# A change to a kernel

A Trainium2 kernel in raw Bass. Each change is traced through the code before it is run; then its result is given, and at the end why.

## The inputs

From the reference program:

~~~python
D_MODEL = 1024
BATCH = 1
SEQ = 256
DEPTH = 2
DEC_BATCH = 8
DEC_SEQ = 16
PAST_LEN = 512
CHUNK = 64
QBLK = 128
N_MIXERS = 2
N_MLA = (DEPTH + 1) // 2
N_RET = DEPTH // 2
MLA_HEADS = D_MODEL // 128
QK_NOPE = 128
QK_ROPE = 64
V_HEAD = 128
Q_LORA = 3 * D_MODEL // 8
KV_LORA = D_MODEL // 4
MLA_SCALE = (QK_NOPE + QK_ROPE) ** -0.5
RET_HEADS = 4
RET_DK = D_MODEL // RET_HEADS
RET_DV = 2 * D_MODEL // RET_HEADS
FFN_DIM = 256 * ((8 * D_MODEL // 3 + 255) // 256)
EPS = 1e-6
ROPE_THETA = 10000.0
kernel_name = 'mla_retention_macaron_stream_step'
_drawn_inputs = setup_inputs
def setup_inputs(seed: int = 0) -> dict:
    key = jax.random.key(seed)
    ks = iter(jax.random.split(key, 40))
    D, F = D_MODEL, FFN_DIM
    def nrm(shape, scale=1.0):
        return jax.random.normal(next(ks), shape, jnp.float32) * scale
    def gain(shape):
        return 1.0 + 0.01 * jax.random.normal(next(ks), shape, jnp.float32)
    return {
        'x_prompt': nrm((BATCH, SEQ, D)),
        'x_sample': nrm((DEC_BATCH, DEC_SEQ, D)),
        'cache_ckv': nrm((N_MLA, DEC_BATCH, PAST_LEN, KV_LORA)),
        'cache_kpe': nrm((N_MLA, DEC_BATCH, PAST_LEN, QK_ROPE)),
        'state_ret': nrm((N_RET, DEC_BATCH, RET_HEADS, RET_DK, RET_DV)),
        'norm_ffn1': gain((DEPTH, D)),
        'w_ffn1_gate': nrm((DEPTH, D, F), D ** -0.5),
        'w_ffn1_up': nrm((DEPTH, D, F), D ** -0.5),
        'w_ffn1_down': nrm((DEPTH, F, D), F ** -0.5),
        'norm_mix': gain((DEPTH, D)),
        'w_dq': nrm((N_MLA, D, Q_LORA), D ** -0.5),
        'q_norm': gain((N_MLA, Q_LORA)),
        'w_uq': nrm((N_MLA, Q_LORA, MLA_HEADS * (QK_NOPE + QK_ROPE)), Q_LORA ** -0.5),
        'w_dkv': nrm((N_MLA, D, KV_LORA + QK_ROPE), D ** -0.5),
        'kv_norm': gain((N_MLA, KV_LORA)),
        'w_uk': nrm((N_MLA, KV_LORA, MLA_HEADS, QK_NOPE), KV_LORA ** -0.5),
        'w_uv': nrm((N_MLA, KV_LORA, MLA_HEADS, V_HEAD), KV_LORA ** -0.5),
        'w_o_mla': nrm((N_MLA, MLA_HEADS * V_HEAD, D), (MLA_HEADS * V_HEAD) ** -0.5),
        'w_ret_in': nrm((N_RET, D, 2 * RET_HEADS * RET_DK + 2 * RET_HEADS * RET_DV), D ** -0.5),
        'ret_gn': gain((N_RET, RET_HEADS * RET_DV)),
        'w_ret_out': nrm((N_RET, RET_HEADS * RET_DV, D), (RET_HEADS * RET_DV) ** -0.5),
        'norm_ffn2': gain((DEPTH, D)),
        'w_ffn2_gate': nrm((DEPTH, D, F), D ** -0.5),
        'w_ffn2_up': nrm((DEPTH, D, F), D ** -0.5),
        'w_ffn2_down': nrm((DEPTH, F, D), F ** -0.5),
        'norm_final': gain((D,)),
    }
def setup_inputs(seed=0):
    import zlib
    import numpy as np
    out = dict(_drawn_inputs(seed))
    spreads = {}
    factors = {'norm_ffn1': 6.905,
     'norm_mix': 3.635,
     'q_norm': 8.0,
     'kv_norm': 5.83,
     'ret_gn': 64.0,
     'norm_ffn2': 21.911,
     'norm_final': 31.365}
    for name, (base, spread) in spreads.items():
        noise = np.random.default_rng([zlib.crc32(name.encode()), seed]).standard_normal(out[name].shape)
        drawn = base * np.exp(spread * noise) if base else spread * noise
        out[name] = jnp.asarray(drawn.astype(out[name].dtype))
    for name, factor in factors.items():
        out[name] = (out[name] * factor).astype(out[name].dtype)
    return out
~~~

## The kernel

This version passes the check below. Parts that the changes do not touch are left out, as marked.

~~~python
from contextlib import ExitStack
import concourse.bass as bass
import numpy as np
from concourse import mybir
from concourse.alu_op_type import AluOpType as ALU
F32 = mybir.dt.float32
F32R = mybir.dt.float32r
ACT = mybir.ActivationFunctionType
AX = mybir.AxisListType
P = 128
D_MODEL, SEQ, DEPTH, DEC_BATCH, DEC_SEQ, PAST_LEN = 1024, 256, 2, 8, 16, 512
CHUNK, QBLK = 64, 128
MLA_HEADS, NOPE, ROPE, Q_LORA, KV_LORA = D_MODEL // 128, 128, 64, 3 * D_MODEL // 8, D_MODEL // 4
MLA_SCALE = (NOPE + ROPE) ** -0.5
RET_HEADS = 4
RET_DK, RET_DV = D_MODEL // RET_HEADS, 2 * D_MODEL // RET_HEADS
FFN_DIM = 256 * ((8 * D_MODEL // 3 + 255) // 256)
EPS = 1e-6
ROPE_THETA = 10000.0
T = SEQ + DEC_BATCH * DEC_SEQ
TT = T // P
KD = D_MODEL // P
KF = FFN_DIM // P
KQ = Q_LORA // P
KV = KV_LORA // P
SLOT = 2 * KD * P
UQ = 2 * (NOPE + ROPE)
HALF = KF // 2
GAINS = [("norm_ffn1", 0), ("norm_mix", 0), ("norm_ffn2", 0), ("norm_ffn1", 1), ("norm_mix", 1), ("norm_ffn2", 1),
         ("norm_final", None), ("q_norm", 0), ("kv_norm", 0), ("ret_gn", 0)]
FINAL_GAIN = 3 * DEPTH * KD
Q_GAIN = FINAL_GAIN + KD
KV_GAIN = Q_GAIN + KQ
# ... lines 34 to 40 stand in the diff
        def sb(name, shape, dt=F32, where=ctx):
            return where.enter_context(nc.sbuf_tensor(name, shape, dt))
        def tile(t, i, n=T):
            flat = t[:, :, :].rearrange("p k n -> p (k n)")
            return flat[:, i * n:(i + 1) * n] if isinstance(i, int) else flat[:, bass.ds(i * n, n)]
        def gain(i):
            return gains[:, i:i + 1] if isinstance(i, int) else gains[:, bass.ds(i, 1)]
        sems = {}
        def sem(name):
            if name not in sems:
                sems[name] = ctx.enter_context(nc.semaphore(name))
            return sems[name]
        X = sb("X", [P, KD, T])
        XH = sb("XH", [P, KD, T], F32R)
        XL = sb("XL", [P, KD, T], F32R)
        RAW = sb("RAW", [P, 2, SLOT])
        WH = sb("WH", [P, 2, SLOT], F32R)
        WL = sb("WL", [P, 2, SLOT], F32R)
        gains = sb("gains", [P, NG])
        ident = sb("ident", [P, P])
        ones = sb("ones", [P, P])
        rsb = sb("rsb", [P, T + TT])
# ... lines 63 to 68 stand in the diff
            AH = sb("AH", [P, KF, T], F32R, r)
            AL = sb("AL", [P, KF, T], F32R, r)
# ... lines 71 to 83 stand in the diff
            if not (isinstance(c, int) and c < 2):
                sp.wait_ge(lo_done, c - 1)
            for (lo, hi), src in pieces:
                dst = RAW[:, s, lo:hi].rearrange("p (k n) -> p k n", n=src.shape[2])
                sp.dma_start(dst, src).then_inc(raw_in[s], 16)
        def cuts(s, width):
            if width != KQ * UQ:
# ... lines 91 to 95 left out
        def split_hi(act, c, s, turn, width):
            act.wait_ge(raw_in[s], 32 * turn + 32)
            if not (isinstance(c, int) and c < 2):
                act.wait_ge(multiplied, c - 1)
            for dst, src in cuts(s, width):
                ins = act.activation(dst(WH), src, ACT.Copy)
            ins.then_inc(hi_done, 1)
        def split_lo(dve, c, s, width):
            dve.wait_ge(hi_done, c + 1)
            for dst, src in cuts(s, width):
                ins = dve.tensor_tensor(dst(WL), src, dst(WH).bitcast(F32), ALU.subtract)
            ins.then_inc(lo_done, 1)
        def product(pe, ps, w, k, xh, xl, first, last):
            wh, wl = w(WH, k), w(WL, k)
            pe.matmul(ps, wh, xh, start=first, stop=False)
            pe.matmul(ps, wh, xl, start=False, stop=False)
            return pe.matmul(ps, wl, xh, start=False, stop=last)
        def norm_tile_act(act, s, m, g, base=0, xh=XH):
            act.wait_ge(sem(f"x_ready{s}"), m + (base + 1))
            act.activation(tile(xh, m), tile(X, m), ACT.Copy, scale=g).then_inc(sem("xh"), 1)
        def norm_tile_dve(dve, s, m, g, xh=XH, xl=XL):
# ... lines 117 to 126 stand in the diff
                pool.wait_ge(sem("sq"), m + (KD - 1) * s)
                pool.tensor_tensor(acc[:, :], acc[:, :], sq[:, 0, :], ALU.add).then_inc(sem("acc"), 1)
        def square_act(act, s, m):
            if m >= 3:
                act.wait_ge(sem("acc"), KD * s + m - 1)
            act.activation(sq[:, m % 2, :] if m else acc[:, :], X[:, m, :], ACT.Square).then_inc(sem("sq" if m else "acc"), 1)
        def norm_adds_pool(pool, s):
            for m in range(1, KD):
                pool.wait_ge(sem("sq"), (KD - 1) * s + m)
                pool.wait_ge(sem("acc"), KD * s + m)
                pool.tensor_tensor(acc[:, :], acc[:, :], sq[:, m % 2, :], ALU.add).then_inc(sem("acc"), 1)
        def norm_sum_pe(pe, s, columns=slice(0, T + TT)):
            pe.wait_ge(sem("acc"), KD * (s + 1))
            for t in range(TT):
                mm = pe.matmul(norm_ps[:, T + t:T + t + 1], acc[:, t * P:(t + 1) * P], ones[:, 0:1], start=True, stop=True)
            if columns.start < T:
                mm = pe.matmul(norm_ps[:, 0:T], ones[:, :], acc[:, :], start=True, stop=True)
            mm.then_inc(sem("sum_done"), 1)
        def norm_root_dve(dve, s, columns=slice(0, T + TT)):
            dve.wait_ge(sem("sum_done"), s + 1)
            dve.tensor_scalar(var[:, columns], norm_ps[:, columns], 1.0 / D_MODEL, EPS, ALU.mult, ALU.add)\
               .then_inc(sem("var_done"), 1)
            dve.wait_ge(sem("var_done"), 2 * s + 1)
            dve.reciprocal(var[:, columns], var[:, columns]).then_inc(sem("var_done"), 1)
# ... lines 151 to 227 stand in the diff
                self.next_widths = next_widths
                self.n0 = f * KF
                self.gate_done, self.scaled = sem("gate_done"), sem("gate_scaled")
                self.silu_done, self.act_done = sem("silu_done"), sem("act_done")
                self.ah_done, self.al_done, self.silu_scaled = sem("ah_done"), sem("al_done"), sem("silu_scaled")
                self.x_ready = sem(f"x_ready{s + 1}")
            def slot(self, c):
                return c % 2
            def load_gate(self, sp, i, j):
                cols = bass.ds((2 * i + j) * P, P)
# ... lines 238 to 244 stand in the diff
                with sp.Fori(0, KD) as m:
                    for j in (0, 1):
                        c = self.c1 + j + 2 * m
                        k0, k1 = j * HALF, j * HALF + HALF // 2
                        cols = bass.ds(m * P, P)
# ... lines 250 to 262 stand in the diff
                                return W[:, s, at:at + P]
                            if first and j == 0 and part == 0:
                                for k in range(KD):
                                    pe.wait_ge(sem("xh"), KD * self.s + k + 1)
                                    pe.matmul(ps[:, 0:T], w(WH, k), self.xh[:, k, :], start=(k == 0), stop=False)
                                for k in range(KD):
                                    pe.matmul(ps[:, 0:T], w(WL, k), self.xh[:, k, :], start=False, stop=False)
                                for k in range(KD):
                                    pe.wait_ge(sem("xl"), KD * self.s + k + 1)
# ... lines 272 to 285 stand in the diff
                        for j in (0, 1):
                            s = (self.c1 + j) % 2
                            pe.wait_ge(lo_done, self.c1 + j + 2 * mm_ + 4 * i + 1)
                            if j == 0 and not first:
                                pe.wait_ge(self.x_ready, 2 * i + (mm_ - 1))
                            def w(W, k):
                                return W[:, s, k * P:(k + 1) * P]
                            for k in range(HALF):
                                kk = j * HALF + k
                                if first and mm_ == 0:
                                    pe.wait_ge(self.al_done, self.n0 + kk + 1)
# ... lines 297 to 304 stand in the diff
            def act(self, act):
                def gate_pair(i, widths):
                    for j in (0, 1):
                        n = 2 * i + j
                        act.wait_ge(self.scaled, n + (self.n0 + 1))
                        act.activation(si[:, j, :], gs[:, j, :], ACT.Silu).then_inc(self.silu_done, 1)
# ... lines 311 to 317 stand in the diff
                    if width:
                        split_hi(act, self.c1 + 2 + j + 2 * m, (self.c1 + j) % 2, (self.c1 + j) // 2 + 1 + m, width)
# ... lines 320 to 332 stand in the diff
                    split(m, 1, HALF * P)
                    normalise(m)
                split(KD - 1, 0, self.next_widths[0])
                normalise(KD - 1)
                split(KD - 1, 1, self.next_widths[1])
                norm_root_act(act, self.s + 1)
            def dve(self, dve):
                def gate_pair(i, widths):
                    for j in (0, 1):
                        n, c = 2 * i + j, self.c0 + j + 2 * i
                        dve.wait_ge(self.gate_done, n + (self.n0 + 1))
                        if isinstance(i, int) and i == 0 and j == 0:
                            dve.wait_ge(sem("rs"), self.s + 1)
                        dve.tensor_tensor(gs[:, j, :], gate_ps[j][:, 0:T], rsb[:, 0:T], ALU.mult).then_inc(self.scaled, 1)
                        dve.wait_ge(self.silu_scaled, n + (self.n0 + 1))
                        dve.wait_ge(multiplied, c + 1)
                        dve.tensor_tensor(au[:, j, :], up_ps[j][:, 0:T], si[:, j, :], ALU.mult).then_inc(self.act_done, 1)
                        split_lo(dve, c + 2, (self.c0 + j) % 2, widths[j])
# ... lines 351 to 357 stand in the diff
                    c = self.c1 + 2 * m
                    if widths[0]:
                        split_lo(dve, c + 2, self.c1 % 2, widths[0])
                    dve.wait_ge(multiplied, c + 2)
                    return c
                def down_pair(i, widths):
                    for q in (0, 1):
                        m = 2 * i + q
                        c = down(m, widths[q])
                        dve.scalar_tensor_tensor(tile(X, m), down_ps[q][:, 0:T], 0.5, tile(X, m), ALU.mult, ALU.add)\
                           .then_inc(self.x_ready, 1)
                        last = isinstance(m, int) and m == KD - 1
# ... lines 370 to 377 left out
                    down_pair(i, (w, w))
                down_pair(KD // 2 - 1, (w, self.next_widths))
                if not self.last:
                    norm_root_dve(dve, self.s + 1)
            def pool(self, pool):
                pool.wait_ge(sem("rs"), self.s + 1)
                with pool.Fori(0, KF // 2) as i:
# ... lines 385 to 426 stand in the diff
        HQ = MLA_HEADS * DEC_SEQ
        PAST, NEW = slice(0, PAST_LEN), slice(PAST_LEN, PAST_LEN + P)
        LR = KV_LORA + ROPE
        HP = PAST_LEN // 2
        KW = HP + DEC_SEQ
        CACHE_ORDER = tuple(range(0, NC, 2)) + tuple(range(1, NC, 2))
        MASK_ROW = (ROPE, ROPE + 32)
# ... lines 434 to 475 left out
        class Mla:
# ... lines 477 to 487 left out
            def sp(self, sp):
# ... lines 489 to 492 left out
                first, second = (0, KD * P), (KD * P, 2 * KD * P)
# ... lines 494 to 502 left out
                sp.dma_start(wuk[:, :, :], a["w_uk"][0].rearrange("(k p) h n -> p k (h n)", p=P)).then_inc(sem("wuk_in"), 16)
                sp.dma_start(wuv[:, :, :], a["w_uv"][0].rearrange("(k p) h n -> p k (h n)", p=P)).then_inc(sem("wuv_in"), 16)
# ... lines 505 to 508 left out
            def sp_attention(self, sp):
                sp.wait_ge(multiplied, self.c0 + 7)
                sp.wait_ge(sem("m_rope"), 3 + 3 * 4)
                for b in range(DEC_BATCH):
                    if b == NCB:
                        for t in range(TT):
                            sp.wait_ge(sem("m_tok"), t + 1)
                            for o, n, lo, hi in (("ckv", KV_LORA, 0, KV_LORA), ("kpe", ROPE, KV_LORA, LR)):
                                if t < SEQ // P:
                                    dst = out[f"new_{o}_prompt"][0, 0, t * P:(t + 1) * P, :]
                                else:
                                    dst = out[f"new_{o}_sample"][0].rearrange("b s d -> (b s) d")
                                sp.dma_start(dst, tok[:, t, lo:hi]).then_inc(sem("stored"), 16)
# ... lines 522 to 524 left out
                                 a["cache_ckv"][0, b].rearrange("(p k) d -> p k d", k=NC)).then_inc(sem(f"cc_in{b % NCB}"), 16)
                    sp.dma_start(cp[:, b % NCB, :, :],
                                 a["cache_kpe"][0, b].rearrange("(p k) d -> p k d", k=NC)).then_inc(sem(f"cc_in{b % NCB}"), 16)
            def pe(self, pe):
                c0 = self.c0
                def projection(q, k_tiles, xh, xl, at, ready, before_last=None):
                    s = (c0 + q) % 2
                    pe.wait_ge(lo_done, c0 + q + 1)
                    banks = (gate_ps[q % 2], up_ps[q % 2])
                    for part, ps in enumerate(banks):
# ... lines 535 to 540 left out
                                pe.wait_ge(sem("xl"), KD * self.s + k + 1)
                            mm = product(pe, ps[:, 0:T], w, k, xh[:, k, :], xl[:, k, :], k == 0, k == k_tiles - 1)
                        mm.then_inc(multiplied if part else sem("m_part0"), 1)
# ... lines 544 to 547 left out
                def q_sum():
                    pe.wait_ge(sem("m_acc_q"), KQ)
                    pe.matmul(norm_ps[:, 0:T], ones[:, :], acc_q[:, :], start=True, stop=True).then_inc(sem("m_ssq"), 1)
                pe.wait_ge(sem("m_proj"), 2)
                projection(2, KD, XH, XL, two, False, q_sum)
                for g in range(4):
                    q, s = 3 + g, (c0 + 3 + g) % 2
                    pe.wait_ge(lo_done, c0 + q + 1)
                    for part in range(3):
# ... lines 557 to 561 left out
                        if part == 1 and g == 0:
                            pe.wait_ge(sem("m_acc_kv"), KV)
                            pe.wait_ge(sem("m_var_q"), 1)
                            pe.matmul(norm_ps[:, 0:T], ones[:, :], acc_kv[:, :], start=True, stop=True).then_inc(sem("m_sskv"), 1)
# ... lines 566 to 569 left out
                        mm.then_inc(multiplied if part == 2 else sem("m_part0"), 1)
                self.pe_prompt(pe)
                self.pe_sample(pe)
                for g in range(KD // 2):
                    q = 7 + g
                    pe.wait_ge(lo_done, c0 + q + 1)
                    s = (c0 + q) % 2
                    if g >= 2:
                        pe.wait_ge(sem(f"x_ready{self.s + 1}"), 2 * g - 2)
                    for part, ps in enumerate((gate_ps[g % 2], up_ps[g % 2])):
                        def w(W, k):
                            return two(W[:, s, :], part, k)
                        for k in range(KD):
                            if g == 0 and part == 0:
                                pe.wait_ge(sem("m_ol"), MLA_HEADS + k // 4 + 1)
                            mm = product(pe, ps[:, 0:T], w, k, XH[:, k, :], XL[:, k, :], k == 0, k == KD - 1)
                        mm.then_inc(multiplied if part else sem("m_o_part0"), 1)
            def proj_before(self, g, part):
                if g == 0:
                    return (3, 4, 1)[part]
                if g == 1:
# ... lines 591 to 596 stand in the diff
                    pe.wait_ge(sem("m_proj"), taken)
                    for e in range(2):
                        for t in range(KV):
                            h = 2 * i + e
                            mm = pe.transpose(ps[:, (e * KV + t) * P:(e * KV + t + 1) * P],
                                              wuk[:, t, h * P:(h + 1) * P], ident[:, :])
                    mm.then_inc(sem("m_wukT"), 1)
# ... lines 604 to 606 left out
                for i, ps in enumerate((down_ps[0], down_ps[1], norm_ps, misc_ps)):
                    kt_, half = i // 2, i % 2
# ... lines 609 to 612 left out
                for t in range(TT):
# ... lines 614 to 621 left out
                    pe.transpose(ps[:, KV_LORA:KV_LORA + P], kpT[:, t * P:(t + 1) * P], ident[:, :]).then_inc(sem("m_tok_turned"), 1)
# ... lines 623 to 631 left out
                def scores(h):
# ... lines 633 to 638 left out
                    at = 0
# ... lines 640 to 654 left out
                def mix(h):
# ... lines 656 to 661 left out
                    at = 0
# ... lines 663 to 776 left out
            def act(self, act):
# ... lines 778 to 824 left out
                for i in range(MLA_HEADS + 3):
# ... lines 826 to 847 left out
                    if 0 <= h < MLA_HEADS:
# ... lines 849 to 851 left out
                        at = 0
                        for blk in range(NP):
                            n = (blk + 1) * QBLK
                            act.activation(pr[:, h % 2, at:at + n], up_ps[h % 2][:, at:at + n], ACT.Exp,
                                           bias=stat[:, h % 2, 2 + blk:3 + blk], scale=MLA_SCALE,
# ... lines 857 to 884 left out
                act.wait_ge(sem("stored"), 16 * 2 * TT)
# ... lines 886 to 896 left out
            def dve(self, dve):
                c0 = self.c0
                dve.wait_ge(sem("rs"), self.s + 1)
# ... lines 900 to 927 left out
                for g in range(4):
                    q = 3 + g
                    for part in range(3):
# ... lines 931 to 934 left out
                        dst = qn[:, 2 * g + part, :] if part < 2 else pe_raw[:, :]
# ... lines 936 to 958 left out
                for i in range(MLA_HEADS + 3):
# ... lines 960 to 967 left out
                    if 0 <= h < MLA_HEADS:
                        dve.wait_ge(sem("m_scores"), h + 1)
                        at = 0
# ... lines 971 to 981 left out
                        at = 0
# ... lines 983 to 1021 left out
                            dve.wait_ge(sem("stored"), 16 * 2 * TT)
# ... lines 1023 to 1028 left out
            def pool(self, pool):
                pool.wait_ge(multiplied, self.c0)
                pool.wait_ge(sem("acc"), KD * (self.s + 1))
                pool.memset(qp[ROPE:P, :, :], 0.0).then_inc(sem("m_mask"), 1)
                pool.memset(kpT[ROPE:P, :], 0.0).then_inc(sem("m_mask"), 1)
                for blk in range(NP):
                    row, q0 = MASK_ROW[blk], blk * QBLK
# ... lines 1036 to 1084 left out
        HV, E, D = RET_DV, RET_DV // P, RET_DK // P
# ... lines 1086 to 1114 left out
        class Retention:
# ... lines 1116 to 1215 left out
                            pe.wait_ge(sem("xl"), KD * self.s + k + 1)
# ... lines 1217 to 1219 left out
            def pe_head(self, pe, h):
                c = self.c0 + self.PER * h
                def slot(q):
                    return (self.c0 + q) % 2
                def values(j):
                    q, rows = 2 + j, KD // 2
                    pe.wait_ge(lo_done, c + (q + 1))
                    for t, ps in enumerate(self.V_BANKS):
                        for k in range(rows):
                            wh, wl = WH[:, slot(q), k * HV:(k + 1) * HV], WL[:, slot(q), k * HV:(k + 1) * HV]
                            xh, xl = (W[:, rows * j + k, t * P:(t + 1) * P] for W in (XH, XL))
# ... lines 1231 to 1242 left out
                for t, ps in enumerate(self.TURNED_K):
                    for d in range(D):
                        at = (t % 2 * D + d) * P
# ... lines 1246 to 1402 left out
                dve.wait_ge(sem("rs"), self.s + 1)
# ... lines 1404 to 1530 left out
        whole, half = (SLOT, SLOT), (0, 0)
# ... lines 1532 to 1536 left out
        def _(sp):
# ... lines 1538 to 1544 left out
            sp.wait_ge(sem("stored"), 16 * STORES)
        @block.gpsimd
        def _(pool):
# ... lines 1548 to 1551 left out
        def _(act):
# ... lines 1553 to 1557 left out
        def _(dve):
# ... lines 1559 to 1563 left out
        def _(pe):
# ... lines 1565 to 1568 left out
def constants():
# ... lines 1570 to 1578 left out
    scale = RET_DK ** -0.5
# ... lines 1580 to 1582 left out
    for g in lg:
        prompt = np.where(i >= p, np.exp(g * np.maximum(i - p, 0)), 0.0) * scale
        mine = (p // DEC_SEQ == j // DEC_SEQ) & (j % DEC_SEQ >= s)
        sample = np.where(mine, np.exp(g * np.maximum(j % DEC_SEQ - s, 0)), 0.0) * scale
        xi = np.broadcast_to(np.exp(g * (j % DEC_SEQ + 1)), (P, P))
        z = np.exp(g * (DEC_SEQ - 1 - s)) * scale
        even = p // DEC_SEQ % 2 == 0
        zeta = [np.exp(g * (SEQ - 1 - p)) * scale, np.exp(g * (SEQ - 1 - P - p)) * scale, z * even, z * ~even,
                np.full((P, 1), np.exp(g * DEC_SEQ)), np.zeros((P, 3))]
# ... lines 1592 to 1614 stand in the diff
~~~

## The check

Each version is built for the chip and then run in the instruction-level simulator with its race detector on. The run must end, and the outputs must be finite and agree with the reference within bounds. A version can fail by a data race, a semaphore race, a deadlock, NaN or inf, wrong values, a read of memory that it has not written, or a refusal by the build. The simulator fills memory that was never written with NaN and refuses most reads of bytes that still belong to an earlier tile.

## Change 1, to the kernel above

~~~diff
--- before.py
+++ after.py
@@ -34,7 +34,7 @@
 RET_GAIN = KV_GAIN + KV
 NG = RET_GAIN + RET_HEADS * RET_DV // P
 N_NORMS = 3 * DEPTH + 1
-STORES = 3 * TT
+STORES = 2 * TT + KD
 def stream_kernel(nc, a, out):
     ctx = ExitStack()
     with ctx:
@@ -63,6 +63,7 @@
         var = sb("var", [P, T + TT])
         sq = sb("sq", [P, 2, T])
         acc = sb("acc", [P, T])
+        root_y = sb("root_y", [P, 4])
         bank = [ctx.enter_context(nc.psum_tensor(f"bank{i}", [P, 512], F32)) for i in range(8)]
         gate_ps, up_ps, down_ps, norm_ps, misc_ps = bank[0:2], bank[2:4], bank[4:6], bank[6], bank[7]
         with ExitStack() as r:
@@ -71,13 +72,10 @@
             gs = sb("gs", [P, 2, T], F32, r)
             si = sb("si", [P, 2, T], F32, r)
             au = sb("au", [P, 2, T], F32, r)
-            ytok = sb("ytok", [P, TT, D_MODEL], F32, r)
+            Y = sb("Y", [P, KD, T], F32, r)
+            spread = sb("spread", [P, TT, P], F32, r)
             X2H = sb("X2H", [P, KD, T], F32R, r)
             X2L = sb("X2L", [P, KD, T], F32R, r)
-        with ExitStack() as r:
-            xtok = sb("xtok", [P, TT, D_MODEL], F32, r)
-            grow0 = sb("grow0", [KD, P], F32, r)
-            grow = sb("grow", [NG - KD, P], F32, r)
         raw_in = [sem("raw_in0"), sem("raw_in1")]
         hi_done, lo_done, multiplied = sem("hi_done"), sem("lo_done"), sem("multiplied")
         def load(sp, c, s, pieces):
@@ -117,10 +115,10 @@
             dve.wait_ge(sem("xh"), m + (KD * s + 1))
             dve.scalar_tensor_tensor(tile(xl, m), tile(X, m), g, tile(xh, m).bitcast(F32),
                                      ALU.mult, ALU.subtract).then_inc(sem("xl"), 1)
-        def norm_sums_pool(pool, s, base=0):
+        def norm_sums_pool(pool, s, base=0, tiles=KD):
             pool.wait_ge(sem(f"x_ready{s}"), base + 1)
             pool.tensor_tensor(acc[:, :], X[:, 0, :], X[:, 0, :], ALU.mult).then_inc(sem("acc"), 1)
-            with pool.Fori(1, KD) as m:
+            with pool.Fori(1, tiles) as m:
                 pool.wait_ge(sem(f"x_ready{s}"), m + (base + 1))
                 pool.wait_ge(sem("acc"), m + KD * s)
                 pool.tensor_tensor(sq[:, 0, :], tile(X, m), tile(X, m), ALU.mult).then_inc(sem("sq"), 1)
@@ -151,77 +149,77 @@
         def norm_root_act(act, s, columns=slice(0, T + TT)):
             act.wait_ge(sem("var_done"), 2 * s + 2)
             act.activation(rsb[:, columns], var[:, columns], ACT.Sqrt).then_inc(sem("rs"), 1)
-        X_HALF = KD // 2
-        def gain_rows(name, li):
-            src = a[name][li] if li is not None else a[name]
-            return src.rearrange("(k p) -> k p", p=P)
+        PAIRS_X = KD // 2
+        def wide(W, s, p):
+            return W[:, s, :].rearrange("p (w k n) -> p w k n", w=2, k=PAIRS_X)[:, :, p, :]
         def start_sp(sp, ffn):
-            ffn.load_gate(sp, 0, 0)
+            for c in (0, 1):
+                cols = slice(c * P, (c + 1) * P)
+                for p in range(PAIRS_X):
+                    if c == 0:
+                        sp.dma_start(X[:, 2 * p:2 * p + 2, :], a["x"][:, 2 * p:2 * p + 2, :]).then_inc(sem(f"x_in{p}"), 16)
+                    for part, w in enumerate((ffn.wg, ffn.wu)):
+                        at = (part * KD + 2 * p) * P
+                        dst = RAW[:, c, at:at + 2 * P].rearrange("p (k n) -> p k n", k=2)
+                        landed = raw_in[c] if p == PAIRS_X - 1 else sem(f"piece_in{c}{p}")
+                        sp.dma_start(dst, w[:, 2 * p:2 * p + 2, cols]).then_inc(landed, 16)
             sp.dma_start(ident[:, :], a["c_ident"]).then_inc(sem("ident_in"), 16)
-            sp.dma_start(grow0[:, :], gain_rows(*GAINS[0])).then_inc(sem("gain0_in"), 16)
-            x_tiles = [a["x_prompt"][0, t * P:(t + 1) * P, :] for t in range(SEQ // P)] + [a["x_sample"].rearrange("b s d -> (b s) d")]
-            for half in range(2):
-                cols = slice(half * D_MODEL // 2, (half + 1) * D_MODEL // 2)
-                for t, src in enumerate(x_tiles):
-                    sp.dma_start(xtok[:, t, cols], src[:, cols]).then_inc(sem(f"xtok_in{half}"), 16)
-            ffn.load_gate(sp, 0, 1)
-            row = 0
-            for name, li in GAINS[1:]:
-                src = gain_rows(name, li)
-                sp.dma_start(grow[row:row + src.shape[0], :], src).then_inc(sem("gain_in"), 16)
-                row += src.shape[0]
         def start_pe(pe):
-            pe.wait_ge(sem("ident_in"), 16)
-            pe.wait_ge(sem("gain0_in"), 16)
-            pe.transpose(misc_ps[:, 0:KD], grow0[:, :], ident[0:KD, 0:KD]).then_inc(sem("gain_turned"), 1)
+            pe.wait_ge(sem("ones_set"), 1)
+            for _ in range(12):
+                pe.matmul(misc_ps[:, 0:P], ones[:, :], ones[:, :], start=True, stop=True)
+        def piece_hi(act, c, p):
+            act.wait_ge(raw_in[c] if p == PAIRS_X - 1 else sem(f"piece_in{c}{p}"), 32)
+            act.activation(wide(WH, c, p), wide(RAW, c, p), ACT.Copy)\
+                .then_inc(hi_done if p == PAIRS_X - 1 else sem("piece_hi"), 1)
+        def piece_lo(dve, c, p):
+            if p == PAIRS_X - 1:
+                dve.wait_ge(hi_done, c + 1)
+            else:
+                dve.wait_ge(sem("piece_hi"), (PAIRS_X - 1) * c + p + 1)
+            dve.tensor_tensor(wide(WL, c, p), wide(RAW, c, p), wide(WH, c, p).bitcast(F32), ALU.subtract)\
+               .then_inc(lo_done if p == PAIRS_X - 1 else sem("piece_lo"), 1)
+        def start_act(act):
+            act.dma_start(gains[:, :], a["gains"]).then_inc(sem("gains_in"), 16)
+            for p in range(PAIRS_X):
+                piece_hi(act, 0, p)
+                if p == 0:
+                    act.wait_ge(sem("gains_in"), 16)
+                act.wait_ge(sem(f"x_in{p}"), 16)
+                for k in (2 * p, 2 * p + 1):
+                    act.activation(XH[:, k, :], X[:, k, :], ACT.Copy, scale=gain(k)).then_inc(sem("xh"), 1)
+            for p in range(PAIRS_X):
+                piece_hi(act, 1, p)
             for k in range(KD):
-                if k % X_HALF == 0:
-                    pe.wait_ge(sem(f"xtok_in{k // X_HALF}"), 16 * TT)
-                if k >= 2:
-                    pe.wait_ge(sem("x_ready0"), k - 1)
-                for t in range(TT):
-                    mm = pe.transpose(down_ps[k % 2][:, t * P:(t + 1) * P], xtok[:, t, k * P:(k + 1) * P],
-                                      ident[:, :])
-                mm.then_inc(sem("x_turned"), 1)
-            pe.wait_ge(sem("gain_in"), 16 * len(GAINS[1:]))
-            pe.wait_ge(sem("gains_set"), 1)
-            pe.transpose(misc_ps[:, 0:NG - KD], grow[:, :], ident[0:NG - KD, 0:NG - KD]).then_inc(sem("gain_turned"), 1)
-        def start_act(act):
-            split_hi(act, 0, 0, 0, SLOT)
-            act.wait_ge(sem("gains_set"), 1)
-            for k in range(KD):
-                norm_tile_act(act, 0, k, gain(k))
-                if k >= 3:
-                    act.wait_ge(sem("acc"), k - 1)
-                act.activation(sq[:, k % 2, :] if k else acc[:, :], X[:, k, :], ACT.Square)\
-                    .then_inc(sem("sq" if k else "acc"), 1)
-            split_hi(act, 1, 1, 0, SLOT)
+                if k == KD // 2:
+                    split_hi(act, 2, 0, 1, SLOT)
+                act.activation(Y[:, k, :] if k else acc[:, :], X[:, k, :], ACT.Square).then_inc(sem("sq" if k else "acc"), 1)
+            split_hi(act, 3, 1, 1, SLOT)
             norm_root_act(act, 0)
         def start_pool(pool):
             pool.memset(ones[:, :], 1.0).then_inc(sem("ones_set"), 1)
+            pool.memset(root_y[:, 3:4], EPS).then_inc(sem("eps_set"), 1)
+        def start_dve(dve):
+            for p in range(PAIRS_X):
+                piece_lo(dve, 0, p)
+                for k in (2 * p, 2 * p + 1):
+                    norm_tile_dve(dve, 0, k, gain(k))
+            for p in range(PAIRS_X):
+                piece_lo(dve, 1, p)
             for k in range(1, KD):
-                pool.wait_ge(sem("sq"), k)
-                pool.wait_ge(sem("acc"), k)
-                pool.tensor_tensor(acc[:, :], acc[:, :], sq[:, k % 2, :], ALU.add).then_inc(sem("acc"), 1)
-        def start_dve(dve):
-            split_lo(dve, 0, 0, SLOT)
-            dve.wait_ge(sem("gain_turned"), 1)
-            dve.tensor_copy(gains[:, 0:KD], misc_ps[:, 0:KD]).then_inc(sem("gains_set"), 1)
-            for k in range(KD + 1):
-                if k < KD:
-                    dve.wait_ge(sem("x_turned"), k + 1)
-                    dve.tensor_copy(X[:, k, :], down_ps[k % 2][:, 0:T]).then_inc(sem("x_ready0"), 1)
-                if k >= 1:
-                    norm_tile_dve(dve, 0, k - 1, gain(k - 1))
-            split_lo(dve, 1, 1, SLOT)
-            dve.wait_ge(sem("gain_turned"), 2)
-            dve.tensor_copy(gains[:, KD:NG], misc_ps[:, 0:NG - KD]).then_inc(sem("gains_set"), 1)
+                if k == KD // 2:
+                    split_lo(dve, 2, 0, SLOT)
+                dve.wait_ge(sem("sq"), k)
+                dve.wait_ge(sem("acc"), k)
+                dve.tensor_tensor(acc[:, :], acc[:, :], Y[:, k, :], ALU.add).then_inc(sem("acc"), 1)
             norm_root_dve(dve, 0)
+            split_lo(dve, 3, 1, SLOT)
         class Ffn:
             def __init__(self, f, li, which, s, c0, next_widths, xh=XH, xl=XL, banks_free=0):
                 self.xh, self.xl, self.banks_free = xh, xl, banks_free
                 self.f, self.s, self.c0, self.c1 = f, s, c0, c0 + KF
-                self.last = s + 1 == N_NORMS - 1
+                self.first, self.last = c0 == 0, s + 1 == N_NORMS - 1
+                self.first_banks = ((down_ps[0], down_ps[1]), (gate_ps[1], up_ps[1])) if self.first else tuple(zip(gate_ps, up_ps))
                 self.wg = a[f"w_ffn{which}_gate"][li].rearrange("(k p) n -> p k n", p=P)
                 self.wu = a[f"w_ffn{which}_up"][li].rearrange("(k p) n -> p k n", p=P)
                 self.wd = a[f"w_ffn{which}_down"][li].rearrange("(k p) n -> p k n", p=P)
@@ -238,7 +236,7 @@
                 load(sp, self.c0 + j + 2 * i, (self.c0 + j) % 2, [((0, KD * P), self.wg[:, :, cols]),
                                                                   ((KD * P, 2 * KD * P), self.wu[:, :, cols])])
             def sp(self, sp):
-                first = 1 if self.c0 == 0 or self.last else 0
+                first = 1 if self.first or self.last else 0
                 with sp.Fori(first, KF // 2) as i:
                     self.load_gate(sp, i, 0)
                     self.load_gate(sp, i, 1)
@@ -250,13 +248,30 @@
                         load(sp, c, (self.c1 + j) % 2,
                              [((0, HALF // 2 * P), self.wd[:, k0:k1, cols]),
                               ((HALF // 2 * P, HALF * P), self.wd[:, k1:k0 + HALF, cols])])
+            def pe_start(self, pe):
+                for j, banks in enumerate(self.first_banks):
+                    for k in range(KD):
+                        if k == KD - 2:
+                            pe.wait_ge(lo_done, j + 1)
+                        elif k % 2 == 0:
+                            pe.wait_ge(sem("piece_lo"), (PAIRS_X - 1) * j + k // 2 + 1)
+                        at = [(part * KD + k) * P for part in (0, 1)]
+                        for n, (W, x, made) in enumerate(((WH, XH, "xh"), (WL, XH, "xh"), (WH, XL, "xl"))):
+                            if j == 0 and n != 1:
+                                pe.wait_ge(sem(made), k + 1)
+                            for part, ps in enumerate(banks):
+                                mm = pe.matmul(ps[:, 0:T], W[:, j, at[part]:at[part] + P], x[:, k, :],
+                                               start=(k == 0 and n == 0), stop=(k == KD - 1 and n == 2))
+                                if k == KD - 1 and n == 2:
+                                    mm.then_inc(multiplied if part else self.gate_done, 1)
             def pe(self, pe):
                 def gate_pair(i, first):
+                    unused = self.first and isinstance(i, int)
                     for j in (0, 1):
                         s = (self.c0 + j) % 2
                         pe.wait_ge(lo_done, self.c0 + j + 2 * i + 1)
                         for part, ps in ((0, gate_ps[j]), (1, up_ps[j])):
-                            if not first:
+                            if not first and not (unused and j == 0):
                                 pe.wait_ge(self.act_done if part else self.scaled, 2 * i + (self.n0 + j - 1))
                             def w(W, k):
                                 at = (part * KD + k) * P
@@ -272,14 +287,20 @@
                                     mm = pe.matmul(ps[:, 0:T], w(WH, k), self.xl[:, k, :], start=False, stop=(k == KD - 1))
                             else:
                                 for k in range(KD):
+                                    if unused and j == 0 and part == 0 and k == 2:
+                                        norm_sum_pe(pe, self.s)
                                     mm = product(pe, ps[:, 0:T], w, k, self.xh[:, k, :], self.xl[:, k, :], k == 0, k == KD - 1)
                             mm.then_inc(multiplied if part else self.gate_done, 1)
                             if first and j == 0 and part == 0:
                                 norm_sum_pe(pe, self.s)
                 if self.banks_free:
                     pe.wait_ge(sem(f"x_ready{self.s}"), self.banks_free)
-                gate_pair(0, True)
-                with pe.Fori(1, KF // 2) as i:
+                if self.first:
+                    self.pe_start(pe)
+                    gate_pair(1, False)
+                else:
+                    gate_pair(0, True)
+                with pe.Fori(2 if self.first else 1, KF // 2) as i:
                     gate_pair(i, False)
                 def down_pair(i, first):
                     for mm_ in (0, 1):
@@ -297,8 +318,6 @@
                                 mm = product(pe, down_ps[mm_][:, 0:T], w, k, AH[:, kk, :], AL[:, kk, :],
                                              kk == 0, kk == KF - 1)
                             mm.then_inc(multiplied, 1)
-                        if self.last and not (first and mm_ == 0):
-                            turn_y(pe, 2 * i + mm_ - 1, 1 - mm_)
                 down_pair(0, True)
                 with pe.Fori(1, KD // 2) as i:
                     down_pair(i, False)
@@ -311,7 +330,14 @@
                         split_hi(act, self.c0 + 2 + j + 2 * i, (self.c0 + j) % 2, (self.c0 + j) // 2 + 1 + i, widths[j])
                         act.wait_ge(self.act_done, n + (self.n0 + 1))
                         act.activation(tile(AH, n), au[:, j, :], ACT.Copy).then_inc(self.ah_done, 1)
-                with act.Fori(0, KF // 2 - 1) as i:
+                if self.first:
+                    for j in (0, 1):
+                        act.wait_ge(self.scaled, j + 1)
+                        act.activation(si[:, j, :], gs[:, j, :], ACT.Silu).then_inc(self.silu_done, 1)
+                    for j in (0, 1):
+                        act.wait_ge(self.act_done, j + 1)
+                        act.activation(AH[:, j, :], au[:, j, :], ACT.Copy).then_inc(self.ah_done, 1)
+                with act.Fori(1 if self.first else 0, KF // 2 - 1) as i:
                     gate_pair(i, (SLOT, SLOT))
                 gate_pair(KF // 2 - 1, (HALF * P, HALF * P))
                 def split(m, j, width):
@@ -320,13 +346,11 @@
                 def normalise(m):
                     norm_tile_act(act, self.s + 1, m, gain(m + KD * (self.s + 1)))
                 if self.last:
-                    for m in range(KD):
-                        if m < KD - 1:
-                            split(m, 0, HALF * P)
-                            split(m, 1, HALF * P)
-                        gain_y(act, m)
-                        if m >= 1:
-                            take_y(act, m - 1)
+                    act.wait_ge(sem("eps_set"), 1)
+                    act.activation(root_y[:, 0:1], root_y[:, 3:4], ACT.Sqrt).then_inc(sem("y_rooted"), 1)
+                    with act.Fori(0, KD - 1) as m:
+                        split(m, 0, HALF * P)
+                        split(m, 1, HALF * P)
                     return
                 with act.Fori(0, KD - 1) as m:
                     split(m, 0, HALF * P)
@@ -351,7 +375,17 @@
                         dve.wait_ge(self.ah_done, n + (self.n0 + 1))
                         dve.tensor_tensor(tile(AL, n), au[:, j, :], tile(AH, n).bitcast(F32), ALU.subtract).then_inc(self.al_done, 1)
                 dve.wait_ge(sem("rs"), self.s + 1)
-                with dve.Fori(0, KF // 2 - 1) as i:
+                if self.first:
+                    for j in (0, 1):
+                        dve.wait_ge(self.gate_done, j + 1)
+                        dve.tensor_tensor(gs[:, j, :], self.first_banks[j][0][:, 0:T], rsb[:, 0:T], ALU.mult).then_inc(self.scaled, 1)
+                    for j in (0, 1):
+                        dve.wait_ge(self.silu_scaled, j + 1)
+                        dve.wait_ge(multiplied, j + 1)
+                        dve.tensor_tensor(au[:, j, :], self.first_banks[j][1][:, 0:T], si[:, j, :], ALU.mult).then_inc(self.act_done, 1)
+                        dve.wait_ge(self.ah_done, j + 1)
+                        dve.tensor_tensor(AL[:, j, :], au[:, j, :], AH[:, j, :].bitcast(F32), ALU.subtract).then_inc(self.al_done, 1)
+                with dve.Fori(1 if self.first else 0, KF // 2 - 1) as i:
                     gate_pair(i, (SLOT, SLOT))
                 gate_pair(KF // 2 - 1, (HALF * P, HALF * P))
                 def down(m, widths):
@@ -385,42 +419,40 @@
                     for j in (0, 1):
                         pool.wait_ge(self.silu_done, 2 * i + (self.n0 + j + 1))
                         pool.tensor_tensor(si[:, j, :], si[:, j, :], rsb[:, 0:T], ALU.mult).then_inc(self.silu_scaled, 1)
-                norm_sums_pool(pool, self.s + 1)
-        TOKEN_COLUMNS = slice(T, T + TT)
-        def gain_y(act, m):
-            act.wait_ge(sem(f"x_ready{N_NORMS - 1}"), m + 1)
-            act.activation(gs[:, m % 2, :], X[:, m, :], ACT.Copy, scale=gain(FINAL_GAIN + m)).then_inc(sem("y_gained"), 1)
-        def turn_y(pe, m, slot):
-            pe.wait_ge(sem("y_gained"), m + 1)
-            if not isinstance(m, int) or m >= 2:
-                pe.wait_ge(sem("y_taken"), m - 1)
+                norm_sums_pool(pool, self.s + 1, tiles=KD - 1 if self.last else KD)
+        def end_pe(pe):
+            sums = norm_ps[:, T:T + TT]
+            pe.wait_ge(sem("acc"), KD * N_NORMS - 1)
+            pe.wait_ge(sem("sq_last"), 1)
             for t in range(TT):
-                mm = pe.transpose(gate_ps[slot][:, t * P:(t + 1) * P], gs[:, slot, t * P:(t + 1) * P], ident[:, :])
-            mm.then_inc(sem("y_turned"), 1)
-        def take_y(act, m):
-            act.wait_ge(sem("y_turned"), m + 1)
-            act.activation(ytok[:, :, m * P:(m + 1) * P],
-                           gate_ps[m % 2][:, 0:T].rearrange("p (t n) -> p t n", n=P), ACT.Copy).then_inc(sem("y_taken"), 1)
-        def end_pe(pe):
-            turn_y(pe, KD - 1, (KD - 1) % 2)
-            norm_sum_pe(pe, N_NORMS - 1, TOKEN_COLUMNS)
+                pe.matmul(sums[:, t:t + 1], acc[:, t * P:(t + 1) * P], ones[:, 0:1], start=True, stop=False)
+                mm = pe.matmul(sums[:, t:t + 1], sq[:, 1, t * P:(t + 1) * P], ones[:, 0:1], start=False, stop=True)
+            mm.then_inc(sem("sum_done"), 1)
+            for t in range(TT):
+                pe.wait_ge(sem("y_spread"), t + 1)
+                mm = pe.matmul(misc_ps[:, t * P:(t + 1) * P], ones[:, :], spread[:, t, :], start=True, stop=True)
+            mm.then_inc(sem("y_root_in"), 1)
         def end_act(act):
-            take_y(act, KD - 1)
-            norm_root_act(act, N_NORMS - 1, TOKEN_COLUMNS)
-            act.wait_ge(sem("rs"), N_NORMS)
-            act.activation(ytok[:, 1, :], ytok[:, 1, :], ACT.Copy, scale=rsb[:, T + 1:T + 2]).then_inc(sem("y_done1"), 1)
+            act.wait_ge(sem(f"x_ready{N_NORMS - 1}"), KD)
+            act.activation(sq[:, 1, :], X[:, KD - 1, :], ACT.Square).then_inc(sem("sq_last"), 1)
+            act.wait_ge(sem("sum_done"), N_NORMS)
+            act.wait_ge(sem("y_rooted"), 1)
+            act.activation(root_y[:, 0:TT], norm_ps[:, T:T + TT], ACT.Sqrt, bias=root_y[:, 3:4], scale=1.0 / D_MODEL)\
+               .then_inc(sem("y_rooted"), 1)
         def end_dve(dve):
-            norm_root_dve(dve, N_NORMS - 1, TOKEN_COLUMNS)
-            dve.wait_ge(sem("y_taken"), KD)
-            dve.wait_ge(sem("rs"), N_NORMS)
-            for t in (0, 2):
-                dve.tensor_scalar(ytok[:, t, :], ytok[:, t, :], rsb[:, T + t:T + t + 1], None, ALU.mult).then_inc(sem("y_done0"), 1)
+            dve.wait_ge(sem("y_rooted"), 2)
+            dve.reciprocal(root_y[:, 0:TT], root_y[:, 0:TT]).then_inc(sem("y_inverse"), 1)
+            dve.wait_ge(sem("y_inverse"), 1)
+            for t in range(TT):
+                dve.tensor_scalar(spread[:, t, :], ident[:, :], root_y[:, t:t + 1], None, ALU.mult).then_inc(sem("y_spread"), 1)
+            dve.wait_ge(sem("y_root_in"), 1)
+            for m in range(KD):
+                dve.scalar_tensor_tensor(Y[:, m, :], X[:, m, :], gain(FINAL_GAIN + m), misc_ps[:, 0:T],
+                                         ALU.mult, ALU.mult).then_inc(sem("y_done"), 1)
         def end_sp(sp):
-            for t in range(TT):
-                sp.wait_ge(sem(f"y_done{t % 2}"), t // 2 + 1)
-                dst = out["y_prompt"][0, t * P:(t + 1) * P, :] if t < SEQ // P else \
-                    out["y_sample"].rearrange("b s d -> (b s) d")
-                sp.dma_start(dst, ytok[:, t, :]).then_inc(sem("stored"), 16)
+            for m in range(KD):
+                sp.wait_ge(sem("y_done"), m + 1)
+                sp.dma_start(out["y"][:, m, :], Y[:, m, :]).then_inc(sem("stored"), 16)
         NP = SEQ // QBLK
         SC = NP * (NP + 1) // 2 * QBLK
         NC = PAST_LEN // P
@@ -591,6 +623,7 @@
                     return (5, 6, 1)[part]
                 return 6 + 3 * (g - 2) + part + 1
             def pe_prompt(self, pe):
+                pe.wait_ge(sem("ident_in"), 16)
                 pe.wait_ge(sem("wuk_in"), 16)
                 pe.wait_ge(sem("wuv_in"), 16)
                 for i, (ps, taken) in enumerate(((gate_ps[1], 15), (up_ps[1], 15), (gate_ps[0], 16), (up_ps[0], 17))):
@@ -1592,23 +1625,32 @@
         heads.append(np.concatenate([prompt, prompt[:, 0:P], sample, xi] + zeta, axis=1))
     return {"c_ident": np.eye(P, dtype=f), "c_mla": mla, "c_rtab": np.concatenate(angles(RET_DK), axis=1),
             "c_ret": np.concatenate(heads, axis=1).astype(f)}
-INPUTS = ["x_prompt", "x_sample", "cache_ckv", "cache_kpe", "state_ret", "norm_ffn1", "w_ffn1_gate", "w_ffn1_up",
-          "w_ffn1_down", "norm_mix", "w_dq", "q_norm", "w_uq", "w_dkv", "kv_norm", "w_uk", "w_uv", "w_o_mla",
-          "w_ret_in", "ret_gn", "w_ret_out", "norm_ffn2", "w_ffn2_gate", "w_ffn2_up", "w_ffn2_down", "norm_final"]
-OUTPUTS = [("y_prompt", (1, SEQ, D_MODEL)), ("y_sample", (DEC_BATCH, DEC_SEQ, D_MODEL)),
+INPUTS = ["cache_ckv", "cache_kpe", "state_ret", "w_ffn1_gate", "w_ffn1_up", "w_ffn1_down", "w_dq", "w_uq", "w_dkv",
+          "w_uk", "w_uv", "w_o_mla", "w_ret_in", "w_ret_out", "w_ffn2_gate", "w_ffn2_up", "w_ffn2_down"]
+OUTPUTS = [("y", (P, KD, T)),
            ("new_ckv_prompt", (1, 1, SEQ, KV_LORA)), ("new_kpe_prompt", (1, 1, SEQ, ROPE)),
            ("new_state_prompt", (1, 1, RET_HEADS, RET_DK, RET_DV)),
            ("new_ckv_sample", (1, DEC_BATCH, DEC_SEQ, KV_LORA)), ("new_kpe_sample", (1, DEC_BATCH, DEC_SEQ, ROPE)),
            ("new_state_sample", (1, DEC_BATCH, RET_HEADS, RET_DK, RET_DV))]
+def rows_on_partitions(x):
+    return x.reshape(-1, P).T
+def tiles_first(x):
+    return x.T.reshape(x.shape[1] // P, P, x.shape[0]).transpose(1, 0, 2)
 def kernel(**inputs):
     import concourse.bacc as bacc
     from concourse.bass_utils import run_bass_kernel_spmd
     nc = bacc.Bacc("TRN2", target_bir_lowering=False, num_devices=1)
     arrays = {f"{n}_dram": np.ascontiguousarray(inputs[n]) for n in INPUTS}
+    frames = np.concatenate([np.asarray(inputs["x_prompt"])[0], np.asarray(inputs["x_sample"]).reshape(-1, D_MODEL)])
+    arrays["x_dram"] = np.ascontiguousarray(tiles_first(frames))
+    arrays["gains_dram"] = np.ascontiguousarray(np.concatenate(
+        [rows_on_partitions(np.asarray(inputs[n])[li] if li is not None else np.asarray(inputs[n])) for n, li in GAINS], axis=1))
     arrays.update({f"{n}_dram": x for n, x in constants().items()})
     a = {n[:-5]: nc.dram_tensor(n, x.shape, mybir.dt.from_np(x.dtype), kind="ExternalInput").ap()
          for n, x in arrays.items()}
     out = {n: nc.dram_tensor(f"{n}_dram", shape, F32, kind="ExternalOutput").ap() for n, shape in OUTPUTS}
     stream_kernel(nc, a, out)
     r = run_bass_kernel_spmd(nc, [arrays], core_ids=[0]).results[0]
-    return tuple(r[f"{n}_dram"] for n, _ in OUTPUTS)
+    y = r["y_dram"].transpose(2, 1, 0).reshape(T, D_MODEL)
+    rest = tuple(r[f"{n}_dram"] for n, _ in OUTPUTS[1:])
+    return (y[:SEQ].reshape(1, SEQ, D_MODEL), y[SEQ:].reshape(DEC_BATCH, DEC_SEQ, D_MODEL)) + rest
~~~

### Trace

Step 1. Hunks in order.
- `STORES` becomes `2 * TT + KD` = 14.
- `root_y` [P,4] is added.
- `ytok` gives way to `Y` [P,KD,T] and `spread` [P,TT,P]. `xtok`, `grow0` and `grow` go.
- `norm_sums_pool` gains `tiles`.
- The start is rewritten: `x_in{p}`, `piece_in{c}{p}`, `piece_hi`, `piece_lo`, `gains_in`, `eps_set`, and warm-up matmuls into `misc_ps`.
- `Ffn` gains `first`, `first_banks` and `pe_start`. Its PE, ACT and DVE loops start one pair later.
- The last FFN loses `turn_y`, `gain_y` and `take_y`.
- The tail is rewritten: `sq_last`, `y_rooted`, `y_inverse`, `y_spread`, `y_root_in`, `y_done`.
- `pe_prompt` waits `ident_in`.
- The host lays out `x`, `gains` and `y`.

Step 2. Space in the FFN region, in bytes per partition. X, XH, XL are 36864; RAW, WH, WL 49152; gains 77*4 = 308; ident and ones 1024; rsb and var 3096; sq 3072; acc 1536; root_y 16. That is 95068. AH and AL are 22*1536*2 = 67584; gs, si, au 9216; Y 12288; spread 1536; X2H and X2L 24576, giving 115200. The total is 210268. The Trainium skill's SBUF page puts trn2 at 224 KiB less 16 KiB, so about 208 KiB. It fits with about 2,500 to spare. Mixer regions move up too, through root_y; their totals cannot be formed.

Step 3. First loads. `at = (part * KD + 2 * p) * P` gives part*1024 + 256p. `wide` splits 2048 as w=2, k=4, n=256, which is the same range. Each `piece_in{c}{p}` gets two DMAs, 32, and `piece_hi` waits 32. Only p=3 uses `raw_in[c]`, leaving 32 there. The later load of c=2 waits `lo_done` 1, so its increments come after; `split_hi(act, 2, 0, 1, SLOT)` waits 64. Chunk 3 is likewise 64 on `raw_in[1]`, and i=1 in the loop asks turn 2, 96, for c=4. The counts agree.

Step 4. Is X or gains read early? ACT waits `gains_in` 16 and `x_in{p}` before each XH tile. DVE reads X and gains only after `xh`, k+1, in `norm_tile_dve`. `x_ready0` is no longer waited in any printed line. The squares run after all four `x_in` waits.

Step 5. `pe_start`. For j=0, k=0,2,4 it waits `piece_lo` 1,2,3, and at k=6 `lo_done` 1. For j=1 the waits are 4,5,6 and `lo_done` 2. DVE produces six `piece_lo` in that order, each after the matching `piece_hi`. Each bank takes `start` once, at k=0 n=0, and the parts sit in different banks, so no clear of written-bits can hit an open group. Per chunk it gives one `gate_done` and one `multiplied`.

Step 6. Could ACT, DVE and PE lock here? ACT does pieces 0, pieces 1, squares 0 to 3, then `split_hi(2)` waiting `multiplied` 1. PE's j=0 needs `lo_done` 1, xh 8 and xl 8, all made before that. DVE adds k=1..3, then `split_lo(2)` waits `hi_done` 3, which ACT gives. PE's `gate_pair(1, False)` needs `lo_done` 3, then `acc` 8 at k=2. DVE reaches acc 8 with squares 4 to 7, which follow `split_hi(2)`. `split_hi(3)` needs `multiplied` 2, from j=1. `norm_root_dve` waits `sum_done`, then `split_lo(3)` gives `lo_done` 4. There is no cycle.

Step 7. Banks after the start. Pair 1, j=0 writes gate_ps[0] and up_ps[0], never used before, so the skipped wait loses nothing. At j=1 it waits `scaled` 2 and `act_done` 2, which cover DVE's reads of gate_ps[1] and up_ps[1]. `norm_sum_pe` interrupts the gate_ps[0] group but writes norm_ps. DVE reads down_ps[0] and down_ps[1] for chunk 0; the down phase rewrites them only after `al_done` 1, which follows both reads.

Step 8. Pair 0 on ACT and DVE. Two silus, pool scales si, DVE makes au after `silu_scaled` and `multiplied` 1 and 2, AH after `act_done`, AL after `ah_done`. Loops from i=1 continue with n=2, c=2: `gate_done` 3, `multiplied` 3. Chunks 2 and 3 were split in the start, and i=1 splits 4 and 5, so none is split twice. The middle trip i=5, j=0 in PE waits `scaled` 9, which is n=8 in the same bank. Right.

Step 9. Sums at the end. `sq` in the start counts 7 and `acc` 8, as later norms expect. With s=6, tiles=7, pool brings acc to 48+1+6 = 55, and PE waits KD*7-1 = 55. ACT writes sq[:,1,:] from tile 7 after `x_ready6` 8; pool writes only sq[:,0,:]. Earlier pool reads of sq[:,1,:] precede the `rs` of their norm. Each column accumulates acc then sq, closed before the next column starts.

Step 10. The last FFN's ACT loop: m=0..6 splits both halves, c1+2 to c1+15. DVE gives splits to m=0..6 and zero widths at m=7. Both come to fourteen.

Step 11. The tail values. The Sqrt has bias root_y[:,3:4], scale 1/1024 and a PSUM input: legal on ScalarE. It writes columns 0 to 2, clear of the eps column, after `y_rooted` 1. DVE inverts after 2 and waits `y_inverse`. spread[:,t,:] is diag(root); ones.T @ spread puts root[j] in every partition. The final `scalar_tensor_tensor` takes X from SBUF and misc_ps from PSUM, one PSUM tensor, which the Trainium skill's PSUM page permits. DVE's own X writes are ordered through x_ready6, ACT and y_rooted.

Step 12. `ident`: the first PE wait was removed with the start transposes; `pe_prompt` now waits before its transposes, and DVE's late read follows through PE. `ones`: PE waits `ones_set`. Stores: end_sp adds 8 to the six tok stores, 14 in all.

Step 13. Does Y or X2H now overlap live mixer bytes? Y takes ytok's place, moved up by `root_y`; X2H moves up by `root_y` and `spread`. Y's first use (squares) precedes every mixer, and its last follows ACT through `y_rooted`. Mixer allocations and the waits on their state stores are left out, as is any later rebinding of the names `Y` or `spread`.

Step 14. Host. `tiles_first` gives [128,8,384], gains [128,77] in GAINS order, and `transpose(2,1,0)` restores d = 128k + p.

Step 15. Nothing found fails. The riskiest new access is chunk 0 in down_ps[0] and down_ps[1], closed by `dve.wait_ge(multiplied, j + 1)` and `al_done`. What remains is unseen aliasing and space in the mixers. The forecast is a pass.

Verdict before the run: it passes the check (chance of passing: 83 in 100).

### Result

The version passed the check. It also gave the right result on a Trainium2 chip.

## Why change 1 passed

A near version read memory that it had not written, or went out of bounds:

~~~text
RuntimeError: Attempt to read data for sbuf tensor root_y (id: 25) accessed memory that's potentially conflicting with
  - nsp (line 42, 
~~~

From that version to this one:

~~~diff
--- before.py
+++ after.py
@@ -64,4 +64,5 @@
         sq = sb("sq", [P, 2, T])
         acc = sb("acc", [P, T])
+        root_y = sb("root_y", [P, 4])
         bank = [ctx.enter_context(nc.psum_tensor(f"bank{i}", [P, 512], F32)) for i in range(8)]
         gate_ps, up_ps, down_ps, norm_ps, misc_ps = bank[0:2], bank[2:4], bank[4:6], bank[6], bank[7]
@@ -73,5 +74,4 @@
             au = sb("au", [P, 2, T], F32, r)
             Y = sb("Y", [P, KD, T], F32, r)
-            root_y = sb("root_y", [P, 4], F32, r)
             spread = sb("spread", [P, TT, P], F32, r)
             X2H = sb("X2H", [P, KD, T], F32R, r)
@@ -424,8 +424,7 @@
             sums = norm_ps[:, T:T + TT]
             pe.wait_ge(sem("acc"), KD * N_NORMS - 1)
+            pe.wait_ge(sem("sq_last"), 1)
             for t in range(TT):
                 pe.matmul(sums[:, t:t + 1], acc[:, t * P:(t + 1) * P], ones[:, 0:1], start=True, stop=False)
-            pe.wait_ge(sem("sq_last"), 1)
-            for t in range(TT):
                 mm = pe.matmul(sums[:, t:t + 1], sq[:, 1, t * P:(t + 1) * P], ones[:, 0:1], start=False, stop=True)
             mm.then_inc(sem("sum_done"), 1)
~~~

The value most easily lost is `EPS`. `pool.memset(root_y[:, 3:4], EPS)` writes it once in `start_pool`, and the last FFN and `end_act` read it only after the mixers have run. The passing code declares `root_y = sb("root_y", [P, 4])` beside `acc`, in the outer context, so no later region can take those bytes.

The near version declared it with `r`, between `Y` and `spread`, in a region whose bytes later tensors reuse. Its message refuses a read of `root_y` as conflicting with `nsp`. That is likely a mixer tensor laid over it, and the read is likely `root_y[:, 3:4]`; the message names neither instruction. The deciding rule comes from the check's text and the message: the simulator refuses most reads of bytes that still belong to another tensor.

The other differing lines matter too. On the skill's PSUM page, a `start=True` matmul clears the written-bits of the whole bank on its quadrants. The near order started all three columns before adding `sq`, so by that page columns 0 and 1 would on the chip have been overwritten with the `sq` part alone and only column 2 added (not run; the refusal came first). The passing loop closes each column before the next starts.

The trace in hindsight. The numbers recount: 210268 bytes, `acc` 55, 14 stores, fourteen splits.

Step 9 closed one real risk, "closed before the next column starts". The other was not closed: step 11 keeps the Sqrt output "clear of the eps column" and step 2 counts `root_y` outside the region, but no step says that EPS must outlive the mixers or names the declaration that ensures it. Step 13 asked that question of Y and X2H only.

Steps 2 and 13 left mixer space and aliasing open on left-out lines; the run settles that the build fits and that no such read or race occurred in the simulator. The chip result was right as well.

To carry over. When a change sets a constant at the start and reads it at the end, check that its tensor is allocated outside every region reused between. When column sums share a PSUM bank, check that each accumulation is finished before the next `start=True`.
